# A change to a kernel

A Trainium2 kernel in Tile. Each change is traced through the code before it is run; then its result is given, and at the end why.

## The inputs

From the reference program:

~~~python
D_MODEL = 1024
BATCH = 1
SEQ = 512
DEPTH = 2
N_A_LAYERS = DEPTH // 2
N_B_LAYERS = DEPTH - N_A_LAYERS
MEM_LEN = 256
MEM_HEADS = 4
MEM_HEAD_DIM = 64
MEM_W = MEM_HEADS * MEM_HEAD_DIM
MIX_W = D_MODEL
MAIN_W = MIX_W - MEM_W
GLA_HEADS = 4
GLA_DV = MAIN_W // GLA_HEADS
GLA_DK = GLA_DV // 2
GLA_RANK = 16
GLA_GATE_NORM = 16.0
GLA_CHUNK = 16
NSA_HEADS = 12
NSA_GROUPS = 4
NSA_HEAD_DIM = MAIN_W // NSA_HEADS
NSA_REP = NSA_HEADS // NSA_GROUPS
CMP_BLOCK = 32
CMP_STRIDE = 16
CMP_HIDDEN = 128
SEL_BLOCK = 64
SEL_TOPK = 16
WINDOW = 512
Q_BLOCK = 64
REL_BUCKETS = 32
REL_MAX_DIST = 128
FFN_DIM = 2816
CONV_WIDTH = 3
EPS = 1e-6
GLA_SIZES = (GLA_HEADS * GLA_DK, GLA_HEADS * GLA_DK, GLA_HEADS * GLA_DV, GLA_HEADS * GLA_DV, GLA_RANK, MEM_W)
GLA_IN = sum(GLA_SIZES)
NSA_SIZES = (NSA_HEADS * NSA_HEAD_DIM, NSA_HEADS * 3, MEM_W)
NSA_IN = sum(NSA_SIZES)
SHARED_KV_W = 6 * NSA_GROUPS * NSA_HEAD_DIM
kernel_name = 'hybrid_gla_nsa_yoco_trunk'
~~~

The reference program's inputs, by name, type and shape:

~~~text
x: float32 [1, 512, 1024]
mem: float32 [1, 256, 1024]
norm_mix: float32 [2, 1024]
norm_mem: float32 [2, 1024]
w_mem_kv: float32 [2, 1024, 512]
w_out: float32 [2, 1024, 1024]
norm_ffn: float32 [2, 1024]
w_up: float32 [2, 1024, 5632]
conv_w: float32 [2, 3, 5632]
conv_b: float32 [2, 5632]
w_down: float32 [2, 2816, 1024]
gla_w_in: float32 [1, 1024, 2576]
gla_w_gate_up: float32 [1, 16, 384]
gla_b_gate: float32 [1, 384]
gla_out_norm: float32 [1, 192]
nsa_w_in: float32 [1, 1024, 1060]
kv_norm: float32 [1024]
w_kv_shared: float32 [1024, 1536]
cmp_pos: float32 [2, 32, 64]
cmp_w1: float32 [2, 2048, 128]
cmp_b1: float32 [2, 128]
cmp_w2: float32 [2, 128, 64]
cmp_b2: float32 [2, 64]
rel_bias: float32 [32, 12]
final_norm: float32 [1024]
~~~

## The kernel

This version passes the check below. Parts that the changes do not touch are left out, as marked.

~~~python
import math
from contextlib import ExitStack
import numpy as np
import concourse.bacc as bacc
import concourse.bass as bass
import concourse.tile as tile
from concourse import mybir
from concourse.bass_utils import run_bass_kernel_spmd
from concourse.masks import make_identity
F32 = mybir.dt.float32
FR = mybir.dt.float32r
AF = mybir.ActivationFunctionType
ALU = mybir.AluOpType
AX = mybir.AxisListType
S = 512
D = 1024
KC = 8
MEM = 256
# ... lines 19 to 75 left out
        tiles = 6 if l else 8
# ... lines 77 to 155 left out
class Trunk:
    def __init__(self, nc, tc, ctx, I, out, W):
        self.nc, self.tc, self.I, self.out, self.W = nc, tc, I, out, W
        P = lambda name, bufs, **kw: ctx.enter_context(tc.tile_pool(name=name, bufs=bufs, **kw))
# ... lines 160 to 162 left out
        self.wraw = P("wraw", 3)
        self.wsp = P("wsp", 3)
        self.tmp = P("tmp", 1)
        self.small = P("small", 4)
        self.psum = P("psum", 1, space=bass.MemoryType.PSUM)
        self.dram = P("dram", 1, space=bass.MemoryType.DRAM)
        self.n = 0
    def t(self, pool, shape, tag, dt=F32, bufs=None):
        self.n += 1
        kw = {} if bufs is None else {"bufs": bufs}
        name = f"{tag}_{self.n}"
        n = math.prod(shape[1:])
        if pool in (self.psum, self.dram, self.small) or n % 64 == 0:
            return pool.tile(shape, dt, tag=tag, name=name, **kw)
        flat = pool.tile([shape[0], (n + 63) // 64 * 64], dt, tag=tag, name=name, **kw)[:, :n]
        dims = "abcd"[:len(shape) - 1]
        return flat.rearrange(f"p ({' '.join(dims)}) -> p {' '.join(dims)}", **dict(zip(dims, shape[1:])))
    def ps(self, tag):
        return self.t(self.psum, [128, 512], tag, bufs={"acc": 2, "sc": 2, "pt": 2, "po": 2}[tag])
    def setup(self):
        nc, I = self.nc, self.I
# ... lines 184 to 234 left out
        wh = self.t(self.wsp, [128, 1024], "wh", FR)[:, :cols]
# ... lines 236 to 270 left out
        wh, wl = w
# ... lines 272 to 275 left out
        at = dict(at)
# ... lines 277 to 325 left out
    def rms_rows(self, N, tag, after=None, pb=None):
# ... lines 327 to 349 left out
    def stack_q(self, qf, pool, qpool, direct=False):
        out = []
        for hh in range(2):
            out.append([self.t(pool, [128, S], f"Q{c}{hh}", FR, bufs=1) for c in "hl"])
            if direct:
                a = slice(64 * hh, 64 * hh + 64)
                for r in (hh, 1 - hh):
                    self.nc.scalar.activation(out[hh][0][64 * r:64 * r + 64], qf[a], AF.Copy)
                    self.nc.vector.tensor_tensor(out=out[hh][1][64 * r:64 * r + 64], in0=qf[a], in1=out[hh][0][a].bitcast(F32), op=ALU.subtract)
                continue
            qd = self.t(qpool, [128, S], "qd", bufs=2)
            self.dup(qd, qf, 64 * hh)
            self.split_to(out[hh][0], out[hh][1], qd)
        return out
    def project_q(self, w, rb, pool, bufs=1, tag="qf"):
        ps = self.ps("acc")
        self.projA(ps, w)
        qf = self.t(pool, [128, S], tag, bufs=bufs)
        self.evacuated = self.nc.vector.scalar_tensor_tensor(out=qf, in0=ps, scalar=-0.125, in1=rb, op0=ALU.mult, op1=ALU.mult)
        return qf
    def mem_kv(self, l, keep, banks="acc"):
        nc, I = self.nc, self.I
        mK = []
        with self.tc.tile_pool(name=f"memp{l}", bufs=2, side="right") as pool:
# ... lines 374 to 403 left out
            values = self.stepsB(f"memv{l}", 0, 4, MEM, pv, mx)
            for _ in range(6):
                next(values)
# ... lines 407 to 417 left out
            for _ in values:
# ... lines 419 to 422 left out
    def mem_att(self, qfs, pool, mK, mV, mo, first, fill, qpool, direct=False):
        nc = self.nc
        Q, P, PT = {}, {}, {}
# ... lines 426 to 443 left out
        def turn(m, qt, between=None):
            ts = slice(128 * qt, 128 * qt + 128)
            if qt == 0:
                PT[m] = [self.t(pool, [128, 2, S], f"mPT{hh}", bufs=1) for hh in range(2)]
            for hh in range(2):
# ... lines 449 to 452 left out
                ins = eng(PT[m][hh][:, :, ts], pt[:, :256].rearrange("p (k t) -> p k t", k=2))
                if between and hh == 0:
                    between(ins)
        def out(m):
            po = self.ps("pt")
            for kt in range(2):
                for hh in range(2):
                    g = 2 * m + hh
                    nc.tensor.matmul(po[64 * hh:64 * hh + 64, :], mV[:, kt, 64 * g:64 * g + 64], PT[m][hh][:, kt, :], start=kt == 0, stop=kt == 1)
# ... lines 462 to 478 left out
    def gla_layer(self):
        nc, I, tc = self.nc, self.I, self.tc
        with ExitStack() as outer:
# ... lines 482 to 488 left out
            with tc.tile_pool(name="glap", bufs=1) as pp:
                qps = [self.ps(tag) for tag in ("acc", "acc", "sc")]
# ... lines 491 to 532 left out
                def queries_keys(i, after=None, steps=()):
                    j, r = divmod(i, 2)
                    qp = qps[i] if i < 3 else self.ps("acc")
                    if i > 1:
                        yield from self.stepsA(qp, self.wget(self.W[("glak", "glaq")[r]][j]), at=steps)
                    sc = DK ** -0.5 if r else 1.0
                    for lo, hi, dst in ((0, DK, qk[:, :, r, j, :]), (DK, 128, qk[32 * j:32 * j + 32, :, r, 3, :])):
                        ins = nc.vector.scalar_tensor_tensor(out=dst, in0=qp[lo:hi].rearrange("p (c t) -> p c t", c=4), scalar=sc,
# ... lines 541 to 631 left out
                with tc.tile_pool(name="memk0", bufs=1, side="right") as mk:
                    mK, mV = self.mem_kv(0, mk, "sc")
                    with tc.tile_pool(name="mema0", bufs=1, side="right") as mp:
# ... lines 635 to 641 left out
                        def values():
                            pv = [self.ps("acc" if t < 2 else "po") for t in range(4)]
                            yield from self.stepsB("glav", 0, 2, 512, pv, self.x)
                            for t in range(4):
                                nc.scalar.activation(v[:, t, :512], pv[t], AF.Copy, scale=rc[:, t:t + 1])
                            for i in (4, 5):
                                yield from queries_keys(i)
                        vs = values()
# ... lines 650 to 659 left out
            with tc.tile_pool(name="glac", bufs=2) as cp:
                mask = self.t(cp, [128, 64, 7], "mask", bufs=1)
                nc.scalar.dma_start(mask, I["c_mask"].rearrange("p (a b) -> p a b", b=7))
                St = [self.t(cp, [DK, DV], f"S{h}", bufs=1) for h in range(4)]
                Cs = [self.t(cp, [128, 128], f"C{i}", bufs=1) for i in range(3)]
# ... lines 665 to 667 left out
                sgT = [self.t(cp, [128, S], f"sg{f}", bufs=1) for f in range(6)]
                main = [None] * 6 + mo
                def gates():
                    for f in range(6):
                        wh, wl = self.wget(self.W["glag"][f])
                        ps = self.ps("acc")
# ... lines 674 to 680 left out
                        u = self.t(cp, [128, S], "u", bufs=1)
# ... lines 682 to 725 left out
                def front(c, h, E, x1, tot):
# ... lines 727 to 736 left out
                    am = self.t(cp, [128, 64, 7], "am")
# ... lines 738 to 746 left out
                def both_backs(c, p, E, x1, tot, Cs_, ss):
# ... lines 748 to 751 left out
                    if c < 3:
                        for po, h in zip(pos, hs):
                            nc.tensor.transpose(po[:, 384:384 + DK], E[:, 7, h, :], self.ident[:DK, :DK])
                        for po in pos:
                            kTs.append(self.t(cp, [128, DK], "kT"))
# ... lines 757 to 761 left out
                    for i, h in enumerate(hs):
# ... lines 763 to 770 left out
                        jk = self.t(cp, [128, DV], "jk", bufs=1)
# ... lines 772 to 780 left out
                    out_ps[m] = self.ps("acc" if m < 2 else "sc")
# ... lines 782 to 803 left out
                decayed = lambda: (self.t(cp, [DK, 8, 4, 128], "E"), self.t(cp, [DK, 4, 64], "x1"), self.t(self.small, [DK, 4, 3], "tot"))
# ... lines 805 to 810 left out
                for c in range(4):
                    more = c < 3
                    if c:
                        backs(c - 1, 1, fr, before)
# ... lines 815 to 843 left out
                    before, now = now, new
                backs(3, 1, fr, before)
# ... lines 846 to 877 left out
                    banks[n] = self.ps("acc" if n - first < 2 else "sc")
# ... lines 879 to 881 left out
                banks[m] = self.ps("acc")
# ... lines 883 to 922 left out
                plain.append((self.wget(self.W[f"up{l}"][n]), self.ps("acc")))
# ... lines 924 to 1222 left out
                ps = self.ps("acc")
# ... lines 1224 to 1278 left out
            ps = self.ps("acc")
# ... lines 1280 to 1297 left out
        at = {5: norm, 6: lambda: turn(0, 1), 8: lambda: turn(1, 1), 10: lambda: turn(2, 1), 11: put, 18: lambda: turn(3, 0), 20: lambda: turn(3, 1)}
# ... lines 1299 to 1324 left out
        nc, I = self.nc, self.I
# ... lines 1326 to 1347 left out
    def nsa_layer(self):
        nc, I, tc = self.nc, self.I, self.tc
        with ExitStack() as outer:
# ... lines 1351 to 1360 left out
            with tc.tile_pool(name="nsap", bufs=2) as pp:
# ... lines 1362 to 1365 left out
                        pk.append(self.ps("acc"))
# ... lines 1367 to 1388 left out
                ps = self.ps("acc")
# ... lines 1390 to 1408 left out
                            ps = self.ps("acc")
# ... lines 1410 to 1427 left out
                        t0 = self.t(pp, [128, 4, S], "T0", bufs=1).rearrange("p g t -> p (g t)")
                        w1 = [t0[:, 1024 * c:1024 * c + 1024] for c in range(2)]
                        for c in range(2):
                            nc.sync.dma_start(w1[c], I["wp"][self.W["cmpw11"][c]])
                    else:
                        w1 = [self.wload(self.W["cmpw10"][c]) for c in range(2)]
                    TP = []
                    for i in range(2):
                        tp = self.t(pp, [128, 8, 128], f"tp{i}", bufs=1)
                        pos = self.vec[:, V_POS + 16 * j + 8 * i:V_POS + 16 * j + 8 * i + 8]
                        ins = nc.vector.tensor_tensor(out=tp, in0=T[j].rearrange("p g (w k r) -> p k (g w) r", k=8, r=2)[:, :, :, 0],
                                                in1=pos.unsqueeze(2).to_broadcast([128, 8, 128]), op=ALU.add)
                        if j:
                            self.behind(ins, hidden)
                        TP.append(tp.rearrange("p k (g w) -> p k g w", g=4))
                    fill(12)
                    ph = self.ps("sc")
                    for p in range(16):
                        wb = w1[p // 8][:, 128 * (p % 8):128 * (p % 8) + 128]
                        nc.tensor.matmul(ph[:, :124], wb, TP[p // 8][:, p % 8, :, p // 8:p // 8 + 31], start=p == 0, stop=p == 15)
                        if p % 4 == 3:
                            fill(6)
                    hb = self.t(self.small, [128, 1], "hb")
                    b1 = self.vec[:, V_CMPB1 + j:V_CMPB1 + j + 1]
                    self.behind(nc.vector.tensor_scalar_mul(hb, b1, 0.5), self.left)
                    th = self.t(pp, [128, 4, 31], "cth", bufs=1)
                    phv = ph[:, :124].rearrange("p (g w) -> p g w", g=4)
                    nc.scalar.activation(th, phv, AF.Tanh, scale=0.5, bias=hb)
                    hu = self.t(pp, [128, 4, 31], "chu", bufs=1)
                    nc.vector.tensor_scalar_add(hu, phv, b1)
                    hid = self.t(pp, [128, 4, 32], "hid", bufs=1)
                    nc.vector.memset(hid, 0.0)
                    hidden = nc.vector.scalar_tensor_tensor(out=hid[:, :, :31], in0=th, scalar=1.0, in1=hu, op0=ALU.add, op1=ALU.mult)
                    fill(12)
                    ps = self.ps("pt")
                    if j == 0:
                        nc.tensor.matmul(ps[:, :128], cw2[:, :128], hid, start=True, stop=True)
                        for hh in range(2):
                            r = slice(64 * hh, 64 * hh + 64)
                            nc.vector.tensor_scalar(kcT[r, :, hh], ps[r, 64 * hh:64 * hh + 64].rearrange("p (g w) -> p g w", g=2), 0.5,
                                                    self.vec[r, V_CMPB2:V_CMPB2 + 1], op0=ALU.mult, op1=ALU.add)
                    else:
                        for g in range(4):
                            r = slice(32 * (g // 2), 32 * (g // 2) + 32)
                            nc.tensor.matmul(ps[r, 64 * (g % 2):64 * (g % 2) + 64], hid[:, g, :], cw2[:, 128:192], start=True, stop=True)
                        vcf = [self.t(pp, [64, 128], f"vcf{g}", bufs=1) for g in range(2)]
                        for g in range(2):
                            nc.gpsimd.memset(vcf[g], 0.0)
                            nc.gpsimd.memset(vcz[g][64:, 1].bitcast(F32), 0.0)
                        for g in range(4):
                            hh = g // 2
                            r = slice(32 * hh, 32 * hh + 31)
                            nc.vector.scalar_tensor_tensor(out=vcf[g % 2][r, 64 * hh:64 * hh + 64], in0=ps[r, 64 * (g % 2):64 * (g % 2) + 64], scalar=0.5,
                                                           in1=b2[r, :], op0=ALU.mult, op1=ALU.add)
                        for g in range(2):
                            for r in (0, 64):
                                nc.scalar.activation(vcz[g][r:r + 64, 0], vcf[g], AF.Copy)
                            nc.vector.tensor_tensor(out=vcz[g][:64, 1], in0=vcf[g], in1=vcz[g][:64, 0].bitcast(F32), op=ALU.subtract)
                for _ in ks:
                    pass
            qp = outer.enter_context(tc.tile_pool(name="nsaq", bufs=1))
            qfs_, Qs, strips, pos, Ps, PTs, scaled = {}, {}, {}, {}, {}, {}, []
            spans = {(0, 3): (slice(0, 256), slice(256, 1280)), (1, 2): (slice(0, 512), slice(512, 1280))}
            by_branch = lambda flat: flat.rearrange("p (b k) -> p b k", b=2)
            steps = [(a, qts) for a in range(6) for qts in ((0, 3), (1, 2))]
            last = []
            def pe(ins):
                if last:
                    tc.add_manual_dep(ins.ins, last[0].ins.name, mybir.DependencyInfo(mybir.DependencyClass.NoSync, mybir.DependencyReason.DATA),
                                      reason="order")
                last[:] = [ins]
            mm = lambda *args, **kw: pe(nc.tensor.matmul(*args, **kw))
            tr = lambda *args: pe(nc.tensor.transpose(*args))
            def project(a):
                wh, wl = self.wget(self.W["nsaq"][a], GMIX)
                ps = self.ps("acc")
                for k in range(KC):
                    ws = slice(128 * k, 128 * k + 128)
                    xh, xl = self.x[k]
                    for i, (u, w) in enumerate(((wh, xh), (wl, xh), (wh, xl))):
# ... lines 1508 to 1514 stand in the diff
                qd = []
                for hh in range(2):
                    qd.append(self.t(qp, [128, S], "qd", bufs=2))
                    self.dup(qd[hh], qfs_[a], 64 * hh)
                strips[a], Qs[a] = [], []
                def strip(hh):
                    st = self.t(qp, [128, 896], "strip", bufs=3)
                    src = self.vecd[a + 6 * hh, :]
                    strips[a].append(st)
                    return nc.sync.dma_start(st, bass.AP(tensor=src.tensor, offset=src.offset + 1, ap=[[1, 128], [1, 896]]))
                def parts(hh):
                    Qs[a].append([self.t(qp, [128, S], f"Q{c}{hh}", FR, bufs=1) for c in "hl"])
                    self.split_to(Qs[a][hh][0], Qs[a][hh][1], qd[hh])
                if a == 0:
                    yield
                    for hh in range(2):
                        self.behind(strip(hh), self.copied)
                    yield
                    parts(0)
                    parts(1)
                    yield
                for hh in range(2 if a else 0):
                    strip(hh)
                    yield
                    parts(hh)
                    yield
            def scores(s):
                a, qts = steps[s]
                for hh in range(2):
                    g = (a + 6 * hh) // 3
                    Q, st = Qs[a][hh], strips[a][hh]
                    f = self.t(self.small, [128, 2, 2], "ssm", bufs=6)
                    flat = self.t(wp, [128, 1280], "P", bufs=3)
                    for j, qt in enumerate(qts):
                        n = 128 * (qt + 1)
                        ts = slice(128 * qt, 128 * qt + 128)
                        P = by_branch(flat[:, spans[qts][j]])
                        bias = bass.AP(tensor=st.tensor, offset=st.offset + 383 + n, ap=[st.ap[0], [-1, n]])
                        mn = self.t(self.small, [128, 2], "smn", bufs=6)
                        for brs in ((0, 1),) if qt < 2 else ((0,), (1,)):
                            sc = self.ps("po" if brs == (1,) else "sc")
                            for i in range(2):
                                mm(sc[:, :n * len(brs)], Q[i][:, ts], K[g][:, brs[0]:brs[-1] + 1, :n], start=i == 0, stop=i == 1)
                            for br in brs:
                                nc.vector.tensor_tensor_reduce(out=P[:, br, :n], in0=sc[:, n * (br - brs[0]):n * (br - brs[0]) + n], in1=bias, scale=1.0, scalar=3e38,
                                                               op0=ALU.add, op1=ALU.min, accum_out=mn[:, br:br + 1])
                                nc.scalar.activation(P[:, br, :n], P[:, br, :n], AF.Exp, scale=-1.0, bias=mn[:, br:br + 1], accum_out=f[:, j, br:br + 1])
                            if qt == qts[1] and brs[-1]:
                                nc.vector.reciprocal(f, f)
                                gt = bass.AP(tensor=gates.tensor, offset=gates.offset + 36 * qts[0] + 18 * hh + 3 * a + 1,
                                             ap=[gates.ap[0], [36 * (qts[1] - qts[0]), 2], [1, 2]])
                                nc.gpsimd.tensor_tensor(out=f, in0=f, in1=gt, op=ALU.mult)
                                for i, t in enumerate(qts):
                                    P = by_branch(flat[:, spans[qts][i]])
                                    for bs in (slice(0, 2),) if t < 2 else (slice(0, 1), slice(1, 2)):
                                        w = bs.stop - bs.start
                                        nc.gpsimd.tensor_tensor(out=P[:, bs], in0=P[:, bs], in1=f[:, i, bs].unsqueeze(2).to_broadcast([128, w, 128 * t + 128]),
                                                                op=ALU.mult)
                                scaled.append((s, hh, flat))
                            yield
            def compressed(a):
                qf = qfs_[a]
                pc = self.ps("sc")
                for n in range(4):
                    self.halves(pc[:, 64 * n:64 * n + 64], qf[:, 128 * (3 - n):128 * (4 - n)], kcT[:, a // 3], mm)
                Pc = self.t(wp, [128, 4, 2, 32], "Pc", bufs=1)
                nc.gpsimd.memset(Pc[:, :, :, 31:32], 1e-30)
                for hh in range(2):
                    st = strips[a][hh]
                    bias = bass.AP(tensor=st.tensor, offset=st.offset + 864, ap=[st.ap[0], [-128, 4], [-16, 31]])
                    nc.vector.tensor_tensor(out=Pc[:, :, hh, 0:31], in0=pc[:, :256].rearrange("p (n b k) -> p n b k", n=4, b=2)[:, :, hh, 0:31], in1=bias, op=ALU.add)
                Pv = Pc.rearrange("p n b k -> p (n b) k")
                mn = self.t(self.small, [128, 8], "cmn")
                nc.vector.tensor_reduce(out=mn, in_=Pv[:, :, 0:31], op=ALU.min, axis=AX.X)
                nc.vector.tensor_tensor(out=Pv[:, :, 0:31], in0=Pv[:, :, 0:31], in1=mn.unsqueeze(2).to_broadcast([128, 8, 31]), op=ALU.subtract)
                nc.scalar.activation(Pv[:, :, 0:31], Pv[:, :, 0:31], AF.Exp, scale=-1.0)
                yield
                nc.gpsimd.tensor_tensor(out=Pv[:, 6:8, :], in0=Pv[:, 6:8, :], in1=cmask.unsqueeze(1).to_broadcast([128, 2, 32]), op=ALU.mult)
                f = self.t(self.small, [128, 8], "cf")
                nc.vector.tensor_reduce(out=f, in_=Pv, op=ALU.add, axis=AX.X)
                nc.vector.reciprocal(f, f)
                g = bass.AP(tensor=gates.tensor, offset=gates.offset + 108 + 3 * a, ap=[gates.ap[0], [-36, 4], [18, 2]])
                nc.gpsimd.tensor_tensor(out=f.rearrange("p (n b) -> p n b", n=4), in0=f.rearrange("p (n b) -> p n b", n=4), in1=g, op=ALU.mult)
                nc.gpsimd.tensor_tensor(out=Pv, in0=Pv, in1=f.unsqueeze(2).to_broadcast([128, 8, 32]), op=ALU.mult)
                yield
                self.split_to(X[:, :, 0], X[:, :, 1], Pc.rearrange("p n b k -> p n (b k)"))
                yield
                pt = self.ps("pt")
                for n in range(4):
                    tr(pt[:, 128 * (3 - n):128 * (4 - n)].bitcast(FR), X[:, n].rearrange("p a b -> p (a b)"), self.identr)
                nc.scalar.activation(PcT, pt, AF.Copy)
                yield
            run = lambda g, n=1: [next(g, None) for _ in range(n)]
            with ExitStack() as ms:
                mk = ms.enter_context(tc.tile_pool(name="memk1", bufs=1, side="right"))
                mK, mV = self.mem_kv(1, mk)
                wp = outer.enter_context(tc.tile_pool(name="nsaw", bufs=1))
                mp = ms.enter_context(tc.tile_pool(name="mema1", bufs=1, side="right"))
                qfs = [self.project_q(self.wget(self.W["nsamq"][m], GMIX), rb, self.tmp, bufs=2, tag="sq") for m in range(2)]
                def values():
                    pv = [self.ps("acc" if t < 2 else "po") for t in range(4)]
                    yield from self.stepsB("nsav", 0, 2, 512, pv, self.x, GKV)
                    for t in range(4):
                        nc.scalar.activation(V[:, t], pv[t].rearrange("p (a d) -> p a d", d=64), AF.Copy, scale=rc[:, t:t + 1])
                def others():
                    gen = project(0)
                    for _ in range(8):
                        yield run(gen, 3)
                    q = queries(0)
                    for i, _ in enumerate(values()):
                        if i == 16:
                            run(q, 2)
                        if i == 24:
                            run(q)
                        yield
                    gen, first = project(1), scores(0)
                    run(c)
                    for i in range(8):
                        if i in (0, 1, 2, 4, 5, 6):
                            run(first)
                        if i == 3:
                            run(c)
                        yield run(gen, 3)
                c = compressed(0)
                vs = others()
                upto = lambda n: lambda: run(vs, n)
                self.mem_att(qfs, mp, mK, mV, mo, upto(8), upto(4), qp)
                for _ in vs:
                    pass
            main = [None] * 6 + mo
            with tc.tile_pool(name="nsac", bufs=2) as cp:
                o = [self.t(self.tmp, [128, S], tag, bufs=n) for tag, n in (("sqacc", 1), ("sq", 2), ("sq", 2))]
                PcT = self.t(cp, [128, S], "PcT", FR, bufs=1)
                X = self.t(cp, [128, 4, 2, 64], "Pcs", FR, bufs=1)
                turned = {}
                def copies():
                    while scaled:
                        s, hh, flat = scaled.pop(0)
                        a, qts = steps[s]
                        direct = s == 11 and hh == 1
                        R = flat if direct else self.t(cp, [128, 1280], "R", FR, bufs=3)
                        for sp, t in zip(spans[qts], qts):
                            n = sp.stop - sp.start
                            for lo in () if direct else (0,) if t < 2 else (0, n // 2):
                                c = slice(sp.start + lo, sp.start + lo + (n if t < 2 else n // 2))
                                nc.sync.dma_start(R[:, c].bitcast(F32), flat[:, c])
                            Ps[a, t, hh] = by_branch(R[:, sp]), F32 if direct else FR
# ... lines 1662 to 1668 stand in the diff
                            PT = PTs[a, qt, hh] = by_branch(flat[:, sp])
                            for brs in ((0, 1),) if qt < 2 else ((0,), (1,)):
                                pt = self.ps("pt" if brs != (1,) else "acc" if s < 8 else "sc" if s == 11 else "pt")
                                for j, br in enumerate(brs):
                                    for kt in range(qt + 1):
                                        tr(pt[:, n * j + 128 * kt:n * j + 128 * kt + 128].bitcast(dt), P[:, br, 128 * kt:128 * kt + 128],
                                           self.identr.bitcast(dt))
                                eng = nc.vector.tensor_copy if qt == 1 or qt == 3 and brs[0] else nc.scalar.copy
                                copied = eng(PT[:, brs[0]:brs[-1] + 1, :], pt[:, :n * len(brs)].rearrange("p (b k) -> p b k", b=len(brs)))
                                turned[eng == nc.scalar.copy] = copied
                                yield
                def values(s):
                    a, qts = steps[s]
                    if qts[0] == 0:
                        pos[a] = self.ps("po")
                        for i in range(2):
                            mm(pos[a], vcz[a // 3][:, i], PcT, start=i == 0, stop=False, skip_group_check=True)
                    po = pos[a]
                    for qt in qts:
                        ts = slice(128 * qt, 128 * qt + 128)
                        T = [PTs.pop((a, qt, hh)) for hh in range(2)]
                        for br in range(2):
                            for kt in range(qt + 1):
                                for hh in range(2):
                                    g = (a + 6 * hh) // 3
                                    mm(po[64 * hh:64 * hh + 64, ts], V[:, kt, 4 * br + g, :], T[hh][:, br, 128 * kt:128 * kt + 128],
                                       start=False, stop=br == 1 and kt == qt, skip_group_check=True)
                        if qt == 2:
                            if a < 3:
                                nc.scalar.copy(o[a], po)
                            else:
                                main[a] = self.split(po, self.xp, [128, S], "x")
                    yield
                def turns():
                    for s in range(12):
                        yield from weights_t(s)
                copies()
                now = turns()
# ... lines 1707 to 1728 stand in the diff
                        run(ahead)
                        if s or i > 1:
# ... lines 1731 to 1737 stand in the diff
                        self.behind(self.made, turned[True])
                        self.behind(self.left, turned[False])
                run(now, 2)
                run(values(11))
            self.w_out(1, main)
    def build(self):
        nc = self.nc
        self.x = [None] * KC
        self.setup()
        self.gla_layer()
        self.ffn(0, False)
# ... lines 1749 to 1755 stand in the diff
        Trunk(nc, tc, ctx, I, out, index).build()
    return nc
def kernel(**inputs):
    arrays, index = host_inputs({k: np.asarray(v) for k, v in inputs.items()})
    nc = build(arrays, index)
    r = run_bass_kernel_spmd(nc, [{f"in_{n}": a for n, a in arrays.items()}], core_ids=[0])
    return np.ascontiguousarray(r.results[0]["out"])[None]
~~~

## The check

Each version is built for the chip and then run in the instruction-level simulator with its race detector on. The run must end, and the outputs must be finite and agree with the reference within bounds. A version can fail by a data race, a semaphore race, a deadlock, NaN or inf, wrong values, a read of memory that it has not written, or a refusal by the build. The simulator fills memory that was never written with NaN and refuses most reads of bytes that still belong to an earlier tile. Tile gives a tile its slot at its first write; tiles of one tag take their slots in the order in which the code first writes them, while other ready work may be reordered; a deadlock over slots is found when the kernel is built.

## Change 1, to the kernel above

~~~diff
--- before.py
+++ after.py
@@ -1508,7 +1508,7 @@
                         mm(ps, u[:, ws], w, start=k + i == 0, stop=k == KC - 1 and i == 2)
                         if k < KC - 1 or i < 2:
                             yield
-                qfs_[a] = self.t(qp, [128, S], "qf", bufs=1)
+                qfs_[a] = self.t(qp, [128, S], "qf", bufs=2)
                 nc.vector.scalar_tensor_tensor(out=qfs_[a], in0=ps, scalar=-0.125, in1=rb, op0=ALU.mult, op1=ALU.mult)
                 yield
             def queries(a):
@@ -1662,7 +1662,7 @@
                 def weights_t(s):
                     a, qts = steps[s]
                     for hh in range(2):
-                        flat = self.t(cp, [128, 1280], "PT", bufs=3)
+                        flat = self.t(cp, [128, 1280], "PT", bufs=4)
                         for sp, qt in zip(spans[qts], qts):
                             n = 128 * (qt + 1)
                             P, dt = Ps.pop((a, qt, hh))
@@ -1707,22 +1707,22 @@
                 main = [None] * 6 + mo
                 for s, (a, qts) in enumerate(steps):
                     ahead = scores(s + 1) if s < 11 else iter(())
-                    before = values(s - 1) if s else iter(())
                     if qts[0] == 0:
                         proj = project(a + 2) if a < 4 else iter(())
                         q = queries(a + 1) if a < 5 else iter(())
                         run(q)
                     for i in range(6):
-                        if i == 4:
-                            run(before)
-                        if a < 5 and i == 4:
-                            if qts[0] == 0:
-                                run(q)
-                                run(q)
-                            else:
-                                c = compressed(a + 1)
-                                run(c)
-                        if i == 3 and not qts[0]:
+                        if i == 2 and s and not qts[0]:
+                            for r in (s - 2, s - 1):
+                                run(values(r))
+                            c = compressed(a)
+                            run(c)
+                        if i == 4 and s == 11:
+                            run(values(10))
+                        if a < 5 and i == 4 and not qts[0]:
+                            run(q)
+                            run(q)
+                        if i == (3 if qts[0] or not s else 4):
                             run(c)
                         if a < 5 and i == 1 and qts[0]:
                             run(q, 2)
@@ -1731,7 +1731,7 @@
                             run(now)
                         copies()
                         run(proj, 2)
-                        if i == 0:
+                        if i == 0 and (qts[0] or not s):
                             run(c)
                     if 8 <= s < 11:
                         main[s - 8] = self.split(o[s - 8], self.xp, [128, S], "x")
@@ -1749,7 +1749,7 @@
         self.nsa_layer()
         self.ffn(1, True)
 def build(arrays, index):
-    nc = bacc.Bacc("TRN2", target_bir_lowering=False, num_devices=1)
+    nc = bacc.Bacc("TRN2", target_bir_lowering=False, num_devices=1, dynamic_dma_scratch_size=8192)
     I = {n: nc.dram_tensor(f"in_{n}", a.shape, mybir.dt.from_np(a.dtype), kind="ExternalInput").ap() for n, a in arrays.items()}
     out = nc.dram_tensor("out", (S, D), F32, kind="ExternalOutput").ap()
     with tile.TileContext(nc) as tc, ExitStack() as ctx:
~~~

### Trace

1. The diff, hunk by hunk.
 - `qf` in pool `qp` goes from 1 slot to 2 (2048 B each per partition).
 - `PT` in `cp` goes from 3 slots to 4 (5120 B each).
 - The main loop moves `values`. Values(s-2) and values(s-1) now run together at trip i=2 of even steps s≥2, values(10) runs at s=11 i=4, and values(11) stays after the loop. `compressed(a)` is created at i=2 of even steps instead of `compressed(a + 1)` at i=4 of odd ones. The places that advance `c` move too. This touches `PcT`, `X`, `Pc`, `strip`, and PSUM tags `po`, `sc`, `pt`.
 - `Bacc` gets `dynamic_dma_scratch_size=8192`.

2. Space. The growth is 5120 + 2048 = 7168 B. The Trainium skill gives the descriptor scratch as 16 KiB per partition; at 8192 B it gives back 8192 B, a net relief of 1024 B. While only the `qf` growth is live, the relief is larger. The full total cannot be formed from the printed lines, but no phase gets tighter by these amounts.

3. Smaller scratch: can it starve a DMA? It holds the descriptor rings of DMAs issued from GpSimd. The printed DMAs are `nc.sync.dma_start` and `nc.scalar.dma_start`, which are hardware-generated and use no such ring. DMAs in left-out lines are not visible, so nothing is claimed about them.

4. Are the transposed weights ready when `values` pops them? Per hh, `weights_t` yields once for the small qt and twice for the large one, so 6 per step. `if s or i > 1` gives 4 advances in step 0 and 6 in each later step. Entering trip i of step s≥1, the count is 6s-2+i.
 - At s=2, i=2 it is 12: weights of steps 0 and 1 are complete, and both are popped.
 - At s=6, i=2 it is 36, which covers steps 4 and 5.
 - At s=11, i=4 it is 68, past the 66 needed for step 10.
 - After the loop it is 70, and `run(now, 2)` gives 72, covering step 11.
 The `values` call stands above `run(now)` in the trip, so the count is exact. The copies and `PTs[...]` entries precede each yield, so no KeyError and no early read arises.

5. Are four `PT` slots enough? Steps s-2 and s-1 hold two tiles each, which is four. The fifth tile's first write comes from `run(now)` at even s, i=2, after both `values` calls in that same trip. At the end, step 10 holds two and step 11 takes two, starting at s=11 i=2; values(10) at i=4 needs no further slot. With three slots step 1 would have blocked; with `bufs=4` it does not.

6. Does every `values(2a)` read the right `PcT`? `compressed` has four parts: scores, gating, split into `X`, and transpose into `PcT`. For a=0, two parts ran in `others()`. Then s=0 i=0 runs part 3 through `(qts[0] or not s)` and i=3 runs part 4. At s=1 the generator is exhausted, so `next(g, None)` does nothing.
 - s=2: i=2 reads `PcT` of a=0 in values(0), then runs part 1 of compressed(1). Trip i=4 runs part 2; trip i=3 does not advance it, and the i=0 call was skipped.
 - s=3: i=0 runs part 3 and i=3 runs part 4.
 - s=4: i=2 reads `PcT` of a=1.
 - s=10 runs parts 1 and 2 of compressed(5), s=11 runs part 3 at i=0 and part 4 at i=3, and values(10) follows at i=4.
 The single `PcT` is overwritten only after its reader in code order, so the tracked dependency protects it. `X` and `Pc` likewise finish with part 4 before the next part 1.

7. Does `qf` hold compressed's input long enough? `project` yields 24 times (23 plus one). `run(proj, 2)` gives 12 advances in each of two steps, so `qfs_[a+2]` is written at s=2a+1, i=5. At that time `qfs_[a+1]` is still waiting for compressed(a+1) at s=2a+2, i=2, so two are live. Its slot is next wanted by `qfs_[a+3]` at s=2a+3, i=5, after that read. For example `qfs_[2]`, at s=1, replaces `qfs_[0]`, whose reads in queries(0) and compressed(0) part 1 are past. `bufs=2` is exactly sufficient.

8. Strips have three slots: can a later strip displace one that compressed(a) still reads? Queries(a+1) writes strip(0) before s=2a i=0, into the third slot, and strip(1) at s=2a i=4, into the slot of `strips[a][0]`. The readers of the latter are scores(2a+1) hh=0 at s=2a trips 0 and 1, and compressed(a) part 1 at trip 2. All precede i=4. `strips[a][1]` is wanted at s=2a+2; its last reads are at s=2a trips 2 and 3. No reader comes after a claimant, so there is no slot cycle. Moving compressed(a) to i=4 would have been tight; `if i == 2` keeps it clear.

9. The `q` calls: two at even s, i=4, and two at odd s, i=1, as before, so both Q halves of the next a exist before scores(2a+2) starts at the next step's i=0 call... Correction: scores(2a+2) runs as `ahead` in step 2a+1. Its hh=0 needs parts(0), done at s=2a i=4; its hh=1 starts at i=2, after `run(q, 2)` at i=1 ran parts(1). This holds.

10. PSUM. `pos[a]` takes one `po` bank and is now opened and evacuated within one trip; `scores` keeps using the two-slot rotation. The accumulation opens with `start=i == 0` over all 512 columns, and later matmuls add to it. The skill says `first_mm` clears only its own bank, and live tiles do not share one, so the group is intact. Part 1's `sc` bank is read by the two adds at once. The `pe` chain follows code order, and each wait in it (turned copies, R DMAs, slot releases) points to code earlier than the matmul. No cycle appears.

11. Outputs. `o[a]` for a<3 is written in values(1), (3), (5) at s=2, 4, 6, before the splits at s=8 to 10. The `x` splits keep their order: main[3] then main[0] at s=8, main[1] at s=9, main[4] then main[2] at s=10, and main[5] last. The two `behind` calls still point to earlier turned copies.

12. Weighing. No fault was found. The riskiest access is values(s-1) reading `PT` at i=2, closed by the advance count of exactly 6s there, with `bufs=4` covering the four live tiles. What remains is the unseen GpSimd DMAs beside the smaller scratch and the unformed space total. The forecast is that the version will pass.

Verdict before the run: it passes the check (chance of passing: 88 in 100).

### Result

The version passed the check.

## Why change 1 passed

A near version deadlocked:

~~~text
DeadlockException: Deadlock detected!
Tile Pc_1569_8527 (needed by I-8528, InstMemset from kernel.py::1581) is waiting for a slot of tag 'Pc' of pool 'nsaw' (bufs=1); all of that tag's slots are held by Pc_1502_8212.
Tile strip_1515_8263 (needed by I-8264, InstDMACopy from kernel.py::1524) is waiting for a slot of tag 'strip' of pool 'nsaq' (bufs=3); all of that tag's slots are held by strip_1427_7881, strip_1450_7962, strip_1487_8119.
Tile qf_1484_8111 (needed by I-8112, InstTensorScalarPtr from kernel.py::1512) is waiting for a slot of tag 'qf' of pool 'nsaq' (bufs=1); all of that tag's slots are held by qf_1416_7848.
[cut]
~~~

From that version to this one:

~~~diff
--- before.py
+++ after.py
@@ -1509,5 +1509,5 @@
                         if k < KC - 1 or i < 2:
                             yield
-                qfs_[a] = self.t(qp, [128, S], "qf", bufs=1)
+                qfs_[a] = self.t(qp, [128, S], "qf", bufs=2)
                 nc.vector.scalar_tensor_tensor(out=qfs_[a], in0=ps, scalar=-0.125, in1=rb, op0=ALU.mult, op1=ALU.mult)
                 yield
~~~

The tight place is the projected query tile. `compressed(a)` reads `qfs_[a]` in its first part, and the change moves that part to trip 2 of even steps. `project(a + 2)` takes 24 advances, two a trip, so `qfs_[a+2]` is first written in trip 5 of the odd step before `compressed(a+1)` starts. At s=1 that is `qfs_[2]`, while `qfs_[1]` is still to be read by `compressed(1)` at s=2, i=2. Two tiles are live, and `bufs=2` on `"qf"` holds them; `qfs_[0]` has had its last reader by then.

The near version differs only there. With one slot the write of the next `qf` must wait for the compressed scores that read the previous one. Those matmuls stand later in the `pe` chain than the projection, whose PSUM bank that write evacuates. The message shows `qf_1484_8111` waiting while `qf_1416_7848` holds the only slot, with `Pc` and `strip` tiles also waiting. That the circle closes through the `pe` order and the `acc` or `sc` banks is likely; the list is cut. The deciding rule comes from the code and the message: a tile's slot is free only after its last reader.

On a chip. No chip run of this version is shown, and a pass in the simulator leaves that open.

The trace in hindsight. The forecast was right. Step 7 decided it: two `qf` tiles are live and the slot count is exactly enough; the near version's deadlock confirms that. Step 10 claims more than is shown where it says each wait in the chain "points to code earlier than the matmul": only printed waits were seen. It is false where it has every `pos[a]` opened and evacuated within one trip: values(10) opens `pos[5]` at s=11, i=4, and values(11) evacuates it after the loop, when no `scores` is left to want a `po` bank. Step 6's "finish with part 4 before the next part 1" holds. Step 8's `strips[a][1]` "wanted at s=2a+2" holds: strip(0) of `queries(a+2)` takes that slot. Its trips of the readers are false: `scores` yields three times per hh, so scores(2a+1) reads `strips[a][0]` at trips 0 to 2 of s=2a and `strips[a][1]` at trips 3 to 5. Both still end before the slot is wanted. Step 9 is false in the same way: hh=1 of scores(2a+2) starts at i=3, not i=2, still after parts(1) at i=1. Steps 2 and 3 rested on left-out lines; the pass settles both for the simulator.

To carry over. When a reader of a single-slot tile is moved later in the code, count how many tiles of that tag are live when the next one is first written, and check `bufs` against that count.
